# A change to a kernel

A Trainium2 kernel in Tile for eight cores. Each change is traced through the code before it is run; then its result is given, and at the end why.

## The inputs

From the reference program:

~~~python
D_MODEL = 1024
BATCH = 1
SEQ = 256
DEPTH = 2
ATT_HEADS = 8
ATT_KV_HEADS = 2
HEAD_DIM = 64
WINDOW = 128
ATT_BLOCK = 128
ATT_WIDTH = ATT_HEADS * HEAD_DIM
KV_WIDTH = ATT_KV_HEADS * HEAD_DIM
CONV_WIDTH = 512
CONV_K = 3
POOL_SIZES = (2, 4, 8, 16)
POOL_GROUP = 128
POOL_WIDTH = 512
SGU_GROUPS = 4
SGU_CHUNK = 128
SGU_WIDTH = 512
SGU_GROUP = SGU_WIDTH // SGU_GROUPS
N_BRANCH = 4
BRANCH_WIDTH = 512
IN_COLS = ATT_WIDTH + 2 * KV_WIDTH + 3 * CONV_WIDTH + POOL_WIDTH + 2 * SGU_WIDTH + N_BRANCH * D_MODEL
FFN_HIDDEN = 2816
N_EXPERTS = 8
TOP_K = 2
N_DENSE = (DEPTH + 1) // 2
N_MOE = DEPTH // 2
RMS_EPS = 1e-6
NEG_INF = -1e30
kernel_name = "hybrid_gated_multimixer_moe_trunk"
_drawn_inputs = setup_float32
def setup_float32(seed: int = 0) -> dict:
    key = jax.random.key(0)
    ks = jax.random.split(key, 24)
    nrm = lambda k, shape, scale: jax.random.normal(k, shape, jnp.float32) * scale
    gain = lambda k, shape: 1.0 + 0.05 * jax.random.normal(k, shape, jnp.float32)
    return {
        "x": nrm(ks[0], (BATCH, SEQ, D_MODEL), 1.0),
        "ln_mix_g": gain(ks[1], (DEPTH, D_MODEL)),
        "w_in": nrm(ks[2], (DEPTH, D_MODEL, IN_COLS), D_MODEL ** -0.5),
        "attn_sinks": nrm(ks[3], (DEPTH, ATT_HEADS), 1.0),
        "conv_w": nrm(ks[4], (DEPTH, CONV_K, CONV_WIDTH), CONV_K ** -0.5),
        "pool_w": nrm(ks[5], (DEPTH, len(POOL_SIZES), POOL_GROUP, POOL_GROUP), POOL_GROUP ** -0.5),
        "pool_scale": gain(ks[6], (DEPTH, POOL_WIDTH)),
        "sgu_w": nrm(ks[7], (DEPTH, SGU_GROUPS, SGU_CHUNK, SGU_CHUNK), SGU_CHUNK ** -0.5),
        "sgu_b": gain(ks[8], (DEPTH, SGU_GROUPS, SGU_CHUNK)),
        "w_branch": nrm(ks[9], (DEPTH, N_BRANCH, BRANCH_WIDTH, D_MODEL), BRANCH_WIDTH ** -0.5),
        "w_out": nrm(ks[10], (DEPTH, D_MODEL, D_MODEL), D_MODEL ** -0.5),
        "ln_ffn_g": gain(ks[11], (DEPTH, D_MODEL)),
        "dense_w_gate": nrm(ks[12], (N_DENSE, D_MODEL, FFN_HIDDEN), D_MODEL ** -0.5),
        "dense_w_up": nrm(ks[13], (N_DENSE, D_MODEL, FFN_HIDDEN), D_MODEL ** -0.5),
        "dense_w_down": nrm(ks[14], (N_DENSE, FFN_HIDDEN, D_MODEL), FFN_HIDDEN ** -0.5),
        "router_w": nrm(ks[15], (N_MOE, D_MODEL, N_EXPERTS), D_MODEL ** -0.5),
        "router_b": nrm(ks[16], (N_MOE, N_EXPERTS), 0.01),
        "moe_w_gate": nrm(ks[17], (N_MOE, N_EXPERTS, D_MODEL, FFN_HIDDEN), D_MODEL ** -0.5),
        "moe_w_up": nrm(ks[18], (N_MOE, N_EXPERTS, D_MODEL, FFN_HIDDEN), D_MODEL ** -0.5),
        "moe_w_down": nrm(ks[19], (N_MOE, N_EXPERTS, FFN_HIDDEN, D_MODEL), FFN_HIDDEN ** -0.5),
        "ln_final_g": gain(ks[20], (D_MODEL,)),
    }
def setup_float32(seed=0):
    import zlib
    import numpy as np
    out = dict(_drawn_inputs(seed))
    spreads = {}
    factors = {'attn_sinks': 2.871, 'router_b': 6.418}
    for name, (base, spread) in spreads.items():
        noise = np.random.default_rng([zlib.crc32(name.encode()), seed]).standard_normal(out[name].shape)
        drawn = base * np.exp(spread * noise) if base else spread * noise
        out[name] = __import__('jax').numpy.asarray(drawn.astype(out[name].dtype))
    for name, factor in factors.items():
        out[name] = (out[name] * factor).astype(out[name].dtype)
    return out
def setup_inputs():
    return {k: jnp.asarray(v).astype(jnp.bfloat16) for k, v in setup_float32(0).items()}
~~~

## The kernel

This version passes the check below. Parts that the changes do not touch are left out, as marked.

~~~python
import ml_dtypes
import numpy as np
import concourse.bass as bass
from concourse import mybir
F32 = mybir.dt.float32
BF = mybir.dt.bfloat16
ALU = mybir.AluOpType
ACTF = mybir.ActivationFunctionType
AX = mybir.AxisListType
D = 1024
S = 256
IN_COLS = 7936
COL_Q, COL_K, COL_V, COL_C, COL_P, COL_U, COL_SV, COL_G = 0, 512, 640, 768, 2304, 2816, 3328, 3840
# ... lines 14 to 20 stand in the diff
def input_shard_spec():
    return {
        "attn_sinks": (None, ALL),
        "conv_w": (None, None, ALL),
        "pool_w": (None, PAIR, None, "hbm"),
# ... lines 26 to 32 stand in the diff
        "dense_w_up": (None, None, ALL),
        "dense_w_down": (None, ALL, None),
        "moe_w_gate": (None, ALL, None, None),
        "moe_w_up": (None, ALL, None, None),
        "moe_w_down": (None, ALL, None, None),
    }
def _tables():
    p = np.arange(128)[:, None]
    f = np.arange(128)[None, :]
    ident = (p == f).astype(np.float32)
    neg = -1e30
    m_prev = np.where(f > p, 0.0, neg)
    m_cur = np.where(f <= p, 0.0, neg)
# ... lines 46 to 53 stand in the diff
    for w in (2, 4, 8, 16):
        cnt = np.minimum(t + 1, w)
# ... lines 56 to 62 stand in the diff
def kernel(tc, ins, outs):
    nc = tc.nc
    out = outs[0]
    pe, dve, act, pool_e, sp = nc.tensor, nc.vector, nc.scalar, nc.gpsimd, nc.sync
    pid = sp.partition_id()
    tab_np, bands_np, f32_np, sel_np = _tables()
    tab_d = nc.inline_tensor(tab_np, name="tab_c")
    bands_d = nc.inline_tensor(bands_np, name="bands_c")
    f32_d = nc.inline_tensor(f32_np, name="f32_c")
    sel_d = nc.inline_tensor(sel_np, name="sel_c")
# ... lines 73 to 75 left out
    with es:
        cst = es.enter_context(tc.sbuf_pool(name="cst", bufs=1))
        exch = es.enter_context(tc.sbuf_pool(name="exch", bufs=1))
        wts = es.enter_context(tc.sbuf_pool(name="wts", bufs=1))
        wk = es.enter_context(tc.sbuf_pool(name="wk", bufs=1))
        wk2 = es.enter_context(tc.sbuf_pool(name="wk2", bufs=2))
        ps = es.enter_context(tc.psum_pool(name="ps", bufs=1))
        cnt = [0]
        def T(pool, shape, dt=BF, name=None, tag=None, **kw):
            cnt[0] += 1
            nm = f"{name}_{cnt[0]}"
            return pool.tile(shape, dt, name=nm, tag=tag or nm, **kw)
        def mm(dt=F32, shape=None):
# ... lines 89 to 102 stand in the diff
        cc = es.enter_context(tc.collective(replica_groups=[list(range(8))],
                                            shared_outs=[r_br[:], r_mg[:], r_x[:], r_st[:], r_a2a[:]], sems=NSEM))
        nsem = [0]
        es.enter_context(tc.manual_schedule(engines={ET.PE, ET.DVE, ET.Activation, ET.Pool, ET.SP}))
        def send(dst, src, kind):
            sem = cc.sems[nsem[0]]
            nsem[0] += 1
            n = cc.remote_dma_broadcast_einops(dst, src, remote_sem=sem, **kind)
            return sem, n, dst
        def land(tok):
            cc.wait_inc(tok[0], tok[1], acquire=[tok[2]])
        SYNC = mybir.DependencyInfo(mybir.DependencyClass.Sync, mybir.DependencyReason.DATA)
        def load(out_, in_, gate=None):
            i = sp.dma_start(out=out_, in_=in_)
            if gate is not None:
                tc.add_manual_dep(i.ins, gate.ins.name, SYNC, reason="load order")
        def mul(out_, a, b):
            return dve.tensor_tensor(out=out_, in0=a, in1=b, op=ALU.mult)
        XT = 45056 + 19 * 4096
# ... lines 122 to 137 stand in the diff
            pass
        def mix_tiles():
# ... lines 140 to 147 stand in the diff
            src = ins["w_in"][l].rearrange("(k p) c -> p k c", p=128)
            def cols(dst, off, n):
                load(dst, src[:, :, bass.ds(off, n)], gate)
            cols(w.w1[:, :, 0:64], pid * 64 + COL_Q, 64)
            cols(w.w1[:, :, 128:192], (pid // 4) * 64 + COL_K, 64)
            cols(w.w1[:, :, 64:128], pid * 64 + COL_C, 64)
            cols(w.w1[:, :, 192:256], pid * 64 + (COL_C + 512), 64)
            cols(w.w2[:, :, 0:64], (pid // 4) * 64 + COL_V, 64)
            cols(w.w2[:, :, 64:192], (pid // 2) * 128 + COL_P, 128)
# ... lines 157 to 207 stand in the diff
        pool_e.memset(mhalf[:], -0.5)
        zpad = T(cst, [128, 258], name="zpad")
        pool_e.memset(zpad[:], 0.0)
        scrap = T(ps, [128, 512], F32, name="scrap", tag="scrap")
        def warm(n, after=None):
            for _ in range(n):
# ... lines 214 to 219 stand in the diff
            junk = T(wts, [128, D], name="junk", offset=XT + b * 2048)
            act.activation(junk[:], xin[:, b], ACTF.Square, accum_out=ssq[:, b:b + 1])
        for k in range(0, 8, 2):
            tp = mm(BF, [128, 1024])
            for kk in range(2):
                for b in range(2):
                    pe.transpose(tp[:, kk * 256 + b * 128:kk * 256 + b * 128 + 128],
                                 xin[:, b, (k + kk) * 128:(k + kk + 1) * 128], ident)
            for kk in range(2):
                if kk:
                    act.activation(x0g[:, k + kk], tp[:, kk * 256:kk * 256 + 256], ACTF.Copy,
                                   scale=gmixf[:, k + kk:k + kk + 1])
                else:
                    dve.tensor_scalar(out=x0g[:, k + kk], in0=tp[:, kk * 256:kk * 256 + 256],
                                      scalar1=gmixf[:, k + kk:k + kk + 1], scalar2=None, op0=ALU.mult)
        def make_rstd(ssq_ap, out_=None):
            r = out_ if out_ is not None else T(wk2, [128, 2], F32, name="rstd", tag="rstd")
# ... lines 237 to 248 left out
        def ssq_landed():
            s_ = T(wk2, [128, 2], F32, name="ssx", tag="ssx")
            dve.tensor_reduce(out=s_[:], in_=r_st[:].rearrange("p r b -> p b r"), axis=AX.X, op=ALU.add)
            return s_
        xres = T(cst, [128, 256], F32, name="xres")
        xresg = T(cst, [128, 256], F32, name="xresg")
        gowf = T(cst, [128, 4], F32, name="gowf")
        hgow = T(cst, [128, 4], F32, name="hgow")
        snkn = T(cst, [128, 2], F32, name="snkn")
        snkf = T(cst, [128, 2], F32, name="snkf")
        plsf = T(cst, [64, 2], F32, name="plsf")
        rbf = T(cst, [128, 8], F32, name="rbf")
        cvf = T(cst, [128, 2, 3], F32, name="cvf")
        diag = []
        wsT = []
        def layer_consts():
            dve.tensor_copy(snkf[:], snk[:])
# ... lines 266 to 302 stand in the diff
                for k in range(8):
                    pe.matmul(p[:, 0:256], lhsT=w.w1[:, k, i * 128:i * 128 + 128], rhs=xg[:, k, :],
                              start=(k == 0), stop=(k == 7))
                return p
            def vproj(b):
                p = mm()
                for k in range(8):
                    pe.matmul(p[:, 0:256], lhsT=xg[:, k, b * 128:b * 128 + 128], rhs=w.w2[:, k, :],
                              start=(k == 0), stop=(k == 7))
                return p
            if tok is None:
                rstd = make_rstd(ssq[:])
                rbc = make_rbc(rstd)
# ... lines 316 to 318 left out
            else:
                land(tok[0])
                land(tok[1])
                rstd = make_rstd(ssq_landed()[:])
                p1 = proj(0)
                p2 = proj(1)
                rbc = make_rbc(rstd)
            t1 = T(wk, [128, 256], name="t1", tag="t31")
# ... lines 327 to 333 stand in the diff
            sc = sm()
            pe.matmul(sc[:, 0:384], lhsT=ident, rhs=amask, start=True, stop=False)
            pe.matmul(sc[:, 0:128], lhsT=t1[0:64, 0:128], rhs=t2[0:64, 0:128], start=False, stop=False)
            pe.matmul(sc[:, 128:384], lhsT=t1[0:64, 128:256], rhs=t2[0:64, 0:256], start=False, stop=True)
            act.activation(vps[:, 0], pv0[:, 0:256], ACTF.Copy, scale=rstd[:, 0:1])
            mx = T(wk2, [128, 2], F32, name="mx", tag="mx")
            dve.reduce_max(out=mx[:, 0:1], in_=sc[:, 0:128], axis=AX.X)
            dve.reduce_max(out=mx[:, 1:2], in_=sc[:, 128:384], axis=AX.X)
            nm = T(wk2, [128, 2], F32, name="nm", tag="nm")
            dve.tensor_scalar(out=nm[:], in0=mx[:], scalar1=-0.125, scalar2=snkn[:, l:l + 1], op0=ALU.mult, op1=ALU.min)
            pr = T(wk, [128, 384], name="pr", tag="pr")
            sums = T(wk2, [128, 2], F32, name="sums", tag="sums")
            se = T(wk2, [128, 2], F32, name="se", tag="se")
            act.activation(pr[:, 0:128], sc[:, 0:128], ACTF.Exp, bias=nm[:, 0:1], scale=0.125, accum_out=sums[:, 0:1])
            act.activation(pr[:, 128:384], sc[:, 128:384], ACTF.Exp, bias=nm[:, 1:2], scale=0.125,
                           accum_out=sums[:, 1:2])
            act.activation(se[:], nm[:], ACTF.Exp, bias=snkf[:, l:l + 1], scale=1.0)
# ... lines 351 to 357 left out
            dve.tensor_scalar(out=prn[:, 128:384], in0=pr[:, 128:384], scalar1=sums[:, 1:2], scalar2=None,
                              op0=ALU.mult)
            act.activation(vps[:, 1], pv1[:, 0:256], ACTF.Copy, scale=rstd[:, 1:2])
            pool_e.tensor_tensor(out=zpad[64:128, 2:258], in0=t2[64:128], in1=t3[64:128], op=ALU.mult)
            pp = mm()
            pe.matmul(pp[:, 0:128], lhsT=vps[:, 0, 64:192], rhs=bands[:, 0:128], start=True, stop=True)
            pe.matmul(pp[:, 128:256], lhsT=vps[:, 0, 64:192], rhs=bands[:, 128:256], start=True, stop=False)
            tpp = sm(BF, [128, 1024])
            for i in range(3):
                pe.transpose(tpp[:, i * 128:i * 128 + 128], prn[:, i * 128:i * 128 + 128], ident)
            pT = T(wk, [128, 384], name="pT", tag="pT")
            act.copy(pT[:], tpp[:, 0:384])
            pe.matmul(pp[:, 128:256], lhsT=vps[:, 1, 64:192], rhs=bands[:, 256:384], start=False, stop=True)
            pl = T(wk, [128, 256], name="pl", tag="pl")
            dve.tensor_copy(pl[:], pp[:, 0:256])
            sg = mm()
# ... lines 374 to 380 stand in the diff
                pe.matmul(cp[64:128, 0:256], lhsT=diag[l][64:128, j], rhs=zpad[64:128, j:j + 256],
                          start=(j == 0), stop=(j == 2))
            o = sm()
            pe.matmul(o[0:64, 0:128], lhsT=vps[:, 0, 0:64], rhs=pT[:, 0:128], start=True, stop=True)
            pe.matmul(o[0:64, 128:256], lhsT=vps[:, 0, 0:64], rhs=pT[:, 128:256], start=True, stop=False)
# ... lines 386 to 436 stand in the diff
            return xs, tx, ts, gate
        wfg = T(wts, [128, 8, FH], name="wfg", offset=W_FFN)
        wfu = T(wts, [128, 8, FH], name="wfu", offset=W_FFN + 5632)
        wfd = T(wts, [128, 3, D], name="wfd", offset=W_FFN + 11264)
        def load_ffn_gu(gate):
            load(wfg[:], ins["dense_w_gate"][0].rearrange("(k p) c -> p k c", p=128), gate)
            load(wfu[:], ins["dense_w_up"][0].rearrange("(k p) c -> p k c", p=128), gate)
        def load_ffn_d(gate):
            load(wfd[:, 0:2], ins["dense_w_down"][0, 0:256].rearrange("(k p) c -> p k c", p=128), gate)
            load(wfd[0:96, 2], ins["dense_w_down"][0, 256:352], gate)
        ORDER = [6, 7, 8, 9, 10, 0, 1, 2, 3, 4, 5]
        wgu, wdn = {}, {}
        def load_gu(c, gate=None):
            pair = []
            for q, nm_ in enumerate(("moe_w_gate", "moe_w_up")):
                t = T(wts, [128, 8, 256], name="wgu", offset=WGU + (c * 2 + q) * 4096)
                load(t[:], ins[nm_][0, 0].rearrange("(k p) c -> p k c", p=128)[:, :, c * 256:c * 256 + 256], gate)
                pair.append(t)
            wgu[c] = pair
        def load_dn(c, gate=None):
            t = T(wts, [128, 2, D], name="wdn", offset=c * 4096)
            load(t[:], ins["moe_w_down"][0, 0, c * 256:c * 256 + 256].rearrange("(k p) c -> p k c", p=128), gate)
# ... lines 459 to 532 stand in the diff
            pe.transpose(tpx[:, b * 128:b * 128 + 128], xres[:, b * 128:b * 128 + 128], identf)
        dve.tensor_copy(xrt[:].rearrange("p b d -> p (b d)"), tpx[:, 0:256])
        land(tx)
        lgp = sm()
        for b in range(2):
            for k in range(8):
                pe.matmul(lgp[:, b * 8:b * 8 + 8], lhsT=r_x[:, k, b * 128:b * 128 + 128], rhs=rw[:, k],
                          start=(k == 0), stop=(k == 7))
# ... lines 541 to 550 stand in the diff
        ixf = T(wk, [128, 2, 2], F32, name="ixf")
        msk = T(wk, [128, 2, 8], name="msk")
        oh = T(wk, [128, 2, 8], F32, name="oh")
        cmb = T(wk, [128, 2, 8], F32, name="cmb")
        for b in range(2):
            dve.scalar_tensor_tensor(out=lg[:, b], in0=lgp[:, b * 8:b * 8 + 8], scalar=rstd[:, b:b + 1], in1=rbf[:],
                                     op0=ALU.mult, op1=ALU.add)
# ... lines 558 to 560 left out
            dve.max_index(out=ix[:, b], in_max=m8[:, b], in_values=lg[:, b])
        dve.tensor_copy(ixf[:], ix[:, :, 0:2])
        for b in range(2):
            dve.tensor_scalar(out=oh[:, b], in0=iota[:, 0:8], scalar1=ixf[:, b, 0:1], scalar2=None, op0=ALU.is_equal)
        for b in range(2):
            dve.scalar_tensor_tensor(out=msk[:, b], in0=iota[:, 0:8], scalar=ixf[:, b, 1:2], in1=oh[:, b],
                                     op0=ALU.is_equal, op1=ALU.add)
# ... lines 568 to 578 stand in the diff
            dve.scalar_tensor_tensor(out=posw[:, b], in0=pos[:, b * 8:b * 8 + 8], scalar=1.0, in1=sel[:], op0=ALU.mult,
                                     op1=ALU.mult, accum_out=po[:, b:b + 1])
        def gather_rows(c0, n):
            it = iotm[:, c0:c0 + n]
            pb = T(wk, [128, 2, n], name="pb", tag="pb")
            for b in range(2):
                dve.tensor_scalar(out=pb[:, b], in0=it, scalar1=po[:, b:b + 1], scalar2=None, op0=ALU.is_equal)
            hg = T(wk, [128, 8, n], name="hg", tag="hg")
            for k0 in (0, 4):
                q = mm()
                for k in range(4):
                    for b in range(2):
                        pe.matmul(q[:, k * n:k * n + n], lhsT=hn[:, b, k0 + k], rhs=pb[:, b], start=(b == 0),
                                  stop=(b == 1))
                if k0:
                    act.copy(hg[:, 4:8].rearrange("p k n -> p (k n)"), q[:, 0:4 * n])
# ... lines 595 to 598 left out
        def weights_of_combine():
# ... lines 600 to 607 left out
            act.activation(ew[:], dm[:], ACTF.Exp)
            w1t = T(wk, [128, 2], F32, name="w1t")
            dve.tensor_scalar(out=w1t[:], in0=ew[:], scalar1=2.0, scalar2=2.0, op0=ALU.mult, op1=ALU.add)
            dve.reciprocal(out=w1t[:], in_=w1t[:])
            mul(ew[:], ew[:], w1t[:])
            for b in range(2):
                dve.tensor_scalar(out=oh[:, b], in0=iota[:, 0:8], scalar1=ixf[:, b, 0:1], scalar2=w1t[:, b:b + 1],
                                  op0=ALU.is_equal, op1=ALU.mult)
                dve.tensor_scalar(out=cmb[:, b], in0=iota[:, 0:8], scalar1=ixf[:, b, 1:2], scalar2=ew[:, b:b + 1],
                                  op0=ALU.is_equal, op1=ALU.mult)
            dve.tensor_tensor(out=cmb[:], in0=cmb[:], in1=oh[:], op=ALU.add)
            return cmaxi
        def moe_pass(c0, n, ry, first):
            it = iotm[:, c0:c0 + n]
            hg = gather_rows(c0, n)
# ... lines 623 to 633 stand in the diff
                return pw
            def scatter_t(b, pw):
                tq = sm(BF, [128, 1024])
                for e in range(8):
                    pe.transpose(tq[0:n, e * 128:e * 128 + 128], pw[:, e, 0:n], ident)
                act.copy(pwT[0:n, b].rearrange("p e t -> p (e t)"), tq[0:n, :])
            pend = None
            nd = 0
            def down(hts, aa):
                nonlocal nd
                for i, (c, h) in enumerate(hts):
                    for y, o0 in ((y0, 0), (y1, 512)):
# ... lines 646 to 648 left out
            for gi, grp in enumerate(groups):
                hts = [(c, h) for c in grp for h in range(2)]
                pg, pu = mm(), mm()
# ... lines 652 to 673 left out
            ys = T(wk, [128, 8, 128], name="ys", tag="ys")
# ... lines 675 to 703 left out
        ts = send(r_st[:], fst[:], AG)
        tx = send(r_f, fs[:].rearrange("p b d -> p (b d)"), AG)
# ... lines 706 to 713 left out
~~~

## The check

Each version is built for the chip and then run in the instruction-level simulator with its race detector on. The run must end, and the outputs must be finite and agree with the reference within bounds. A version can fail by a data race, a semaphore race, a deadlock, NaN or inf, wrong values, a read of memory that it has not written, or a refusal by the build. The simulator fills memory that was never written with NaN and refuses most reads of bytes that still belong to an earlier tile. Tile gives a tile its slot at its first write; tiles of one tag take their slots in the order in which the code first writes them, while other ready work may be reordered; a deadlock over slots is found when the kernel is built.

## Change 1, to the kernel above

~~~diff
--- before.py
+++ after.py
@@ -14,7 +14,7 @@
 FH = 352
 EH = 2816
 NHT = 22
-CAP = 64
+CAP = 96
 EPS = 1e-6
 ALL = ("core_a", "core_b", "hbm")
 PAIR = ("core_a", "core_b")
@@ -26,7 +26,7 @@
         "pool_scale": (None, ALL),
         "sgu_w": (None, PAIR, None, None),
         "sgu_b": (None, PAIR, None),
-        "w_branch": (None, None, None, ALL),
+        "w_branch": (None, "hbm", None, PAIR),
         "w_out": (None, None, ALL),
         "ln_ffn_g": (None, ALL),
         "dense_w_gate": (None, None, ALL),
@@ -46,8 +46,7 @@
     amask = np.concatenate([m_cur, m_prev, m_cur], axis=1)
     upper = (p <= f).astype(np.float32)
     strict = (p < f).astype(np.float32)
-    ones = np.ones((128, 128), np.float32)
-    tab = np.concatenate([ident, amask, upper, strict, ones], axis=1)
+    tab = np.concatenate([ident, amask, upper, strict], axis=1)
     bands = []
     t = np.arange(256)[None, :]
     s = np.arange(256)[:, None]
@@ -56,7 +55,7 @@
         m = ((s <= t) & (s > t - w)) / cnt - (s == t)
         bands.append(np.concatenate([m[:128, :128], m[:128, 128:], m[128:, 128:]], axis=1))
     bands = np.concatenate(bands, axis=1)
-    f32 = np.concatenate([ident, ones, np.broadcast_to(np.arange(256)[None, :], (128, 256))], axis=1)
+    f32 = np.broadcast_to(np.arange(256)[None, :], (128, 256))
     sel = np.concatenate([np.broadcast_to(np.eye(8)[e][None, :], (128, 8)) for e in range(8)], axis=1)
     return (tab.astype(ml_dtypes.bfloat16), bands.astype(ml_dtypes.bfloat16),
             np.ascontiguousarray(f32, dtype=np.float32), np.ascontiguousarray(sel, dtype=np.float32))
@@ -89,14 +88,13 @@
             return T(ps, shape or [128, 512], dt, name="mm", tag="mm", bufs=4)
         def sm(dt=F32, shape=None):
             return T(ps, shape or [128, 512], dt, name="sm", tag="sm", bufs=2)
-        r_br = T(exch, [128, 8, 512], name="r_br")
-        r_mg = T(exch, [128, 8, 256], name="r_mg")
+        r_br = T(exch, [128, 8, 256], name="r_br")
+        r_mg = T(exch, [128, 2, 8, 256], name="r_mg")
         r_x = T(exch, [128, 8, 256], name="r_x")
         r_st = T(exch, [128, 8, 2], F32, name="r_st")
         r_a2a = T(exch, [128, 8, 256], name="r_a2a")
-        r_xt = r_a2a
-        r_y = r_mg[:].rearrange("p r f -> p (r f)")[:, 0:1024].rearrange("p (r f) -> p r f", r=8)
-        r_f = r_br[:].rearrange("p r f -> p (r f)")[:, 0:2048].rearrange("p (r f) -> p r f", r=8)
+        r_y = r_mg[:].rearrange("p i r f -> p (i r f)")[:, 0:1024].rearrange("p (r f) -> p r f", r=8)
+        r_f = r_br[:]
         AG = dict(repeat="R p f -> S p R f")
         A2A = dict(rearrange="R p S f -> S p R f")
         NSEM = 18
@@ -122,16 +120,17 @@
         xin = T(wts, [128, 2, D], name="xin", offset=XT + 4096)
         for b in range(2):
             load(xin[:, b], ins["x"][0, b * 128:b * 128 + 128])
-        tab = T(cst, [128, 896], name="tab")
-        ident, amask, upper, strict, ones = (tab[:, 0:128], tab[:, 128:512], tab[:, 512:640],
-                                             tab[:, 640:768], tab[:, 768:896])
+        tab = T(cst, [128, 768], name="tab")
+        ident, amask, upper, strict = tab[:, 0:128], tab[:, 128:512], tab[:, 512:640], tab[:, 640:768]
         act.dma_start(out=tab[:], in_=tab_d[:, :])
         gmix = T(cst, [128, 8], name="gmix")
         act.dma_start(out=gmix[:], in_=ins["ln_mix_g"][0].rearrange("(k p) -> p k", p=128),
                       allow_slow_non_contiguous=True)
-        tf = T(cst, [128, 512], F32, name="tf")
-        act.dma_start(out=tf[:], in_=f32_d[:, :])
-        identf, onesf, iota = tf[:, 0:128], tf[:, 128:256], tf[:, 256:512]
+        ones = T(cst, [128, 128], name="ones")
+        dve.memset(ones[:], 1.0)
+        onesf = T(cst, [128, 128], F32, name="onesf")
+        dve.memset(onesf[:], 1.0)
+        identf = T(cst, [128, 128], F32, name="identf")
         W_FFN = 24 * 1024 + 512
         WGU = 22 * 2048
         class MixW:
@@ -140,8 +139,8 @@
             w = MixW()
             w.w1 = T(wts, [128, 8, 384], name="w1", offset=0)
             w.w2 = T(wts, [128, 8, 256], name="w2", offset=6144)
-            w.w3 = T(wts, [128, 8, 4, 128], name="w3", offset=10240)
-            w.wb = T(wts, [128, 2, 8, 128], name="wb", offset=18432)
+            w.w3 = T(wts, [128, 8, 2, 256], name="w3", offset=10240)
+            w.wb = T(wts, [128, 8, 256], name="wb", offset=18432)
             w.wo = T(wts, [128, 8, 128], name="wo", offset=22528)
             return w
         def load_proj(w, l, gate=None):
@@ -157,51 +156,57 @@
             cols(w.w2[:, :, 192:256], pid * 64 + COL_SV, 64)
             cols(w.w1[:, :, 320:384], pid * 64 + (COL_C + 1024), 64)
             cols(w.w1[:, :, 256:320], pid * 64 + COL_U, 64)
-        def load_gates(w, l, gate=None):
+        def load_gates(w, l, j, gate=None):
             src = ins["w_in"][l].rearrange("(k p) c -> p k c", p=128)
-            for n in range(4):
-                load(w.w3[:, :, n, :], src[:, :, bass.ds(pid * 128 + (COL_G + n * 1024), 128)], gate)
+            load(w.w3[:, :, j, :],
+                 src[:, :, bass.ds((pid % 2) * 2048 + (pid // 2) * 256 + (COL_G + j * 1024), 256)], gate)
         def load_branch(w, l, gate=None):
-            for n in range(4):
-                load(w.wb[64 * (n % 2):64 * (n % 2) + 64, n // 2],
-                     ins["w_branch"][l, n].rearrange("(r p) c -> p r c", p=64), gate)
+            for j in range(2):
+                load(w.wb[64 * j:64 * j + 64], ins["w_branch"][l, j].rearrange("(r p) c -> p r c", p=64), gate)
         def load_out(w, l, gate=None):
             load(w.wo[:], ins["w_out"][l].rearrange("(k p) c -> p k c", p=128), gate)
         mw0 = mix_tiles()
         load_proj(mw0, 0)
-        load_gates(mw0, 0)
+        load_gates(mw0, 0, 0)
+        load_gates(mw0, 0, 1)
         load_branch(mw0, 0)
         load_out(mw0, 0)
-        apid = act.partition_id()
+        ppid = pool_e.partition_id()
+        snk = T(cst, [128, 2], name="snk")
+        pool_e.dma_start(out=snk[:], in_=ins["attn_sinks"].rearrange("l h -> h l").broadcast_to([128, 2]),
+                         allow_slow_non_contiguous=True)
+        convw = T(cst, [128, 2, 3], name="convw")
+        pool_e.dma_start(out=convw[64:128], in_=ins["conv_w"].rearrange("l j c -> c l j"),
+                         allow_slow_non_contiguous=True)
+        sgw = T(cst, [128, 2, 128], name="sgw")
+        pool_e.dma_start(out=sgw[:], in_=ins["sgu_w"].rearrange("l g t s -> t (l g) s"))
+        sgb = T(cst, [1, 2, 128], name="sgb")
+        pool_e.dma_start(out=sgb[:], in_=ins["sgu_b"].rearrange("l g t -> g l t"))
+        bands = T(cst, [128, 384], name="bands")
+        pool_e.dma_start(out=bands[:], in_=bands_d[:, bass.ds((ppid // 2) * 384, 384)])
+        plw = T(cst, [128, 2, 64], name="plw")
+        pool_e.dma_start(out=plw[:], in_=ins["pool_w"].rearrange("l g c d -> c (l g) d"))
+        pls = T(cst, [64, 2], name="pls")
+        pool_e.dma_start(out=pls[:], in_=ins["pool_scale"].rearrange("l c -> c l"), allow_slow_non_contiguous=True)
         xown = T(cst, [128, 2, 128], name="xown")
-        act.dma_start(out=xown[:], in_=ins["x"][0].rearrange("(b p) d -> p b d", p=128)[:, :, bass.ds(apid * 128, 128)])
-        bands = T(cst, [128, 384], name="bands")
-        act.dma_start(out=bands[:], in_=bands_d[:, bass.ds((apid // 2) * 384, 384)])
-        convw = T(cst, [128, 2, 3], name="convw")
-        act.dma_start(out=convw[64:128], in_=ins["conv_w"].rearrange("l j c -> c l j"), allow_slow_non_contiguous=True)
-        snk = T(cst, [128, 2], name="snk")
-        act.dma_start(out=snk[:], in_=ins["attn_sinks"].rearrange("l h -> h l").broadcast_to([128, 2]),
-                      allow_slow_non_contiguous=True)
-        sgw = T(cst, [128, 2, 128], name="sgw")
-        act.dma_start(out=sgw[:], in_=ins["sgu_w"].rearrange("l g t s -> t (l g) s"))
-        sgb = T(cst, [1, 2, 128], name="sgb")
-        act.dma_start(out=sgb[:], in_=ins["sgu_b"].rearrange("l g t -> g l t"))
-        plw = T(cst, [128, 2, 64], name="plw")
-        act.dma_start(out=plw[:], in_=ins["pool_w"].rearrange("l g c d -> c (l g) d"))
-        pls = T(cst, [64, 2], name="pls")
-        act.dma_start(out=pls[:], in_=ins["pool_scale"].rearrange("l c -> c l"), allow_slow_non_contiguous=True)
         gow = T(cst, [128, 4], name="gow")
-        act.dma_start(out=gow[:, 0:2], in_=ins["ln_ffn_g"].rearrange("l p -> p l"), allow_slow_non_contiguous=True)
-        act.dma_start(out=gow[:, 2:3], in_=ins["ln_mix_g"][1:2].rearrange("l p -> p l")[bass.ds(apid * 128, 128)],
-                      allow_slow_non_contiguous=True)
         sel = T(cst, [128, 8], F32, name="sel")
-        act.dma_start(out=sel[:], in_=sel_d[:, bass.ds(apid * 8, 8)])
         rw = T(cst, [128, 8, 8], name="rw")
-        act.dma_start(out=rw[:], in_=ins["router_w"][0].rearrange("(k p) e -> p k e", p=128))
         rb = T(cst, [128, 8], name="rb")
-        act.dma_start(out=rb[:], in_=ins["router_b"].broadcast_to([128, 8]))
         gfin = T(cst, [128, 128], name="gfin")
-        act.dma_start(out=gfin[:], in_=ins["ln_final_g"][None, :][:, bass.ds(apid * 128, 128)].broadcast_to([128, 128]))
+        iota = T(cst, [128, 256], F32, name="iota")
+        def late_params(gate):
+            load(xown[:], ins["x"][0].rearrange("(b p) d -> p b d", p=128)[:, :, bass.ds(pid * 128, 128)], gate)
+            sp.dma_start(out=gow[:, 0:2], in_=ins["ln_ffn_g"].rearrange("l p -> p l"), allow_slow_non_contiguous=True)
+            sp.dma_start(out=gow[:, 2:3], in_=ins["ln_mix_g"][1:2].rearrange("l p -> p l")[bass.ds(pid * 128, 128)],
+                         allow_slow_non_contiguous=True)
+        def router_params(gate):
+            load(sel[:], sel_d[:, bass.ds(pid * 8, 8)], gate)
+            load(rw[:], ins["router_w"][0].rearrange("(k p) e -> p k e", p=128), gate)
+            load(rb[:], ins["router_b"].broadcast_to([128, 8]), gate)
+            load(gfin[:], ins["ln_final_g"][None, :][:, bass.ds(pid * 128, 128)].broadcast_to([128, 128]), gate)
+            load(iota[:], f32_d[:, :], gate)
+        late_params(None)
         negid = T(cst, [128, 128], name="negid")
         iotm = T(cst, [128, 256], F32, name="iotm")
         mhalf = T(cst, [128, 2], F32, name="mhalf")
@@ -214,6 +219,7 @@
                 pe.matmul(scrap[:], lhsT=ident, rhs=tab[:, 128:640], start=True, stop=True)
         gmixf = T(cst, [128, 8], F32, name="gmixf")
         dve.tensor_copy(gmixf[:], gmix[:])
+        dve.tensor_copy(identf[:], ident)
         ssq = T(cst, [128, 2], F32, name="ssq")
         x0g = T(wts, [128, 8, 256], name="x0g", offset=XT + 8192)
         for b in range(2):
@@ -266,37 +272,39 @@
             dve.tensor_scalar(out=snkn[:], in0=snk[:], scalar1=-1.0, scalar2=None, op0=ALU.mult)
             dve.tensor_copy(cvf[64:128], convw[64:128])
             dve.tensor_copy(plsf[:], pls[:])
-            dve.tensor_copy(gowf[:, 0:3], gow[:, 0:3])
-            dve.tensor_scalar(out=hgow[:, 0:3], in0=gow[:, 0:3], scalar1=0.5, scalar2=None, op0=ALU.mult)
-            dve.tensor_copy(rbf[:], rb[:])
+            tp_ = sm(BF, [128, 1024])
+            for l in range(2):
+                pe.transpose(tp_[:, l * 128:128 + l * 128], sgw[:, l], ident)
+            for l in range(2):
+                w = T(cst, [128, 128], name="wsT")
+                mul(w[:], tp_[:, l * 128:128 + l * 128], upper)
+                wsT.append(w)
+                dg = T(cst, [128, 3, 64], name="cdiag")
+                for j in range(3):
+                    pool_e.tensor_scalar(out=dg[64:128, j], in0=tab[64:128, 64:128], scalar1=cvf[64:128, l, j:j + 1],
+                                         scalar2=None, op0=ALU.mult)
+                diag.append(dg)
+        def residual_consts():
             tp_ = sm(BF, [128, 1024])
             for b in range(2):
                 pe.transpose(tp_[:, b * 128:b * 128 + 128], xown[:, b], ident)
-            for l in range(2):
-                pe.transpose(tp_[:, 256 + l * 128:384 + l * 128], sgw[:, l], ident)
+            dve.tensor_copy(gowf[:, 0:3], gow[:, 0:3])
+            dve.tensor_scalar(out=hgow[:, 0:3], in0=gow[:, 0:3], scalar1=0.5, scalar2=None, op0=ALU.mult)
             dve.tensor_copy(xres[:], tp_[:, 0:256])
             dve.tensor_scalar(out=xresg[:], in0=xres[:], scalar1=gowf[:, 0:1], scalar2=None, op0=ALU.mult)
-            for l in range(2):
-                w = T(cst, [128, 128], name="wsT")
-                mul(w[:], tp_[:, 256 + l * 128:384 + l * 128], upper)
-                wsT.append(w)
-                dg = T(cst, [128, 3, 64], name="cdiag")
-                for j in range(3):
-                    dve.tensor_scalar(out=dg[64:128, j], in0=tab[64:128, 64:128], scalar1=cvf[64:128, l, j:j + 1],
-                                      scalar2=None, op0=ALU.mult)
-                diag.append(dg)
         def router_consts():
+            dve.tensor_copy(rbf[:], rb[:])
             dve.tensor_scalar(out=negid[:], in0=ident, scalar1=-1024.0, scalar2=None, op0=ALU.mult)
-            dve.tensor_scalar(out=iotm[:], in0=iota, scalar1=-1024.0, scalar2=None, op0=ALU.add)
+            dve.tensor_scalar(out=iotm[:], in0=iota[:], scalar1=-1024.0, scalar2=None, op0=ALU.add)
         def send_stats(sqsrc):
             sq = T(wk, [128, 256], name="sq", tag="sq")
             act.activation(sq[:], sqsrc, ACTF.Square)
             p = sm()
             for b in range(2):
-                pe.matmul(p[:, b:b + 1], lhsT=sq[:, b * 128:b * 128 + 128], rhs=tab[:, 768:769], start=True, stop=True)
+                pe.matmul(p[:, b:b + 1], lhsT=sq[:, b * 128:b * 128 + 128], rhs=ones[:, 0:1], start=True, stop=True)
             st = T(wk, [128, 2], F32, name="st", tag="st")
-            dve.tensor_copy(st[:], p[:, 0:2])
-            return send(r_st[:], st[:], AG)
+            gate = dve.tensor_copy(st[:], p[:, 0:2])
+            return send(r_st[:], st[:], AG), gate
         def mixer(l, xg, tok, w, first_consts, loads):
             def proj(i):
                 p = mm()
@@ -327,7 +335,20 @@
             t2 = T(wk, [128, 256], name="t2", tag="t32")
             t3 = T(wk, [128, 256], name="t3", tag="t33")
             vps = T(wk, [128, 2, 256], name="vps", tag="vps")
-            ybr = T(wk, [128, 2, 256], name="ybr", tag="ybr")
+            ybr = T(wk, [128, 4, 2, 256], name="ybr", tag="ybr")
+            th = T(wk, [128, 2, 2, 256], name="th", tag="ys")
+            gall = T(wk, [128, 2, 2, 256], F32, name="gall", tag="hn")
+            mall = T(wk, [128, 2, 2, 256], F32, name="mall", tag="pwT")
+            def gates(j):
+                p = mm()
+                for i in range(2):
+                    for k in range(8):
+                        pe.matmul(p[:, i * 256:i * 256 + 256], lhsT=w.w3[:, k, j, i * 128:i * 128 + 128],
+                                  rhs=xg[:, k, :], start=(k == 0), stop=(k == 7))
+                g = gall[:, j]
+                for i in range(2):
+                    mul(g[:, i], p[:, i * 256:i * 256 + 256], rbc[:])
+                act.activation(th[:, j], g, ACTF.Tanh, scale=0.5)
             mul(t1[:], p1[:, 0:256], rbc[:])
             mul(t2[:], p2[:, 0:256], rbc[:])
             pv0 = vproj(0)
@@ -374,7 +395,7 @@
             for b in range(2):
                 pe.matmul(sg[0:64, b * 128:b * 128 + 128], lhsT=vps[:, b, 192:256], rhs=wsT[l][:], start=True,
                           stop=False)
-                pe.matmul(sg[0:64, b * 128:b * 128 + 128], lhsT=tab[0:1, 768:832], rhs=sgb[0:1, l], start=False,
+                pe.matmul(sg[0:64, b * 128:b * 128 + 128], lhsT=ones[0:1, 0:64], rhs=sgb[0:1, l], start=False,
                           stop=True)
             cp = mm()
             for j in range(3):
@@ -386,51 +407,52 @@
             pe.matmul(o[0:64, 128:256], lhsT=vps[:, 1, 0:64], rhs=pT[:, 256:384], start=False, stop=True)
             pq = mm()
             pe.matmul(pq[0:64, 0:256], lhsT=plw[:, l], rhs=pl[:], start=True, stop=True)
-            mul(ybr[64:128, 1], sg[0:64, 0:256], t3[0:64])
-            mul(ybr[64:128, 0], cp[64:128, 0:256], t1[64:128])
-            last = act.copy(ybr[0:64, 0], o[0:64, 0:256])
-            act.activation(ybr[0:64, 1], pq[0:64, 0:256], ACTF.Copy, scale=plsf[:, l:l + 1])
-            tb = send(r_br[:], ybr[:].rearrange("p n t -> p (n t)"), AG)
+            mul(ybr[64:128, 0, 1], sg[0:64, 0:256], t3[0:64])
+            mul(ybr[64:128, 0, 0], cp[64:128, 0:256], t1[64:128])
+            act.activation(ybr[0:64, 0, 1], pq[0:64, 0:256], ACTF.Copy, scale=plsf[:, l:l + 1])
+            last = act.copy(ybr[0:64, 0, 0], o[0:64, 0:256])
+            dve.tensor_copy(ybr[64:128, 1:4].rearrange("p s n t -> p s (n t)"),
+                            ybr[64:128, 0:1].rearrange("p s n t -> p s (n t)").broadcast_to([64, 3, 512]))
+            dve.tensor_copy(ybr[0:64, 1:4].rearrange("p s n t -> p s (n t)"),
+                            ybr[0:64, 0:1].rearrange("p s n t -> p s (n t)").broadcast_to([64, 3, 512]))
+            tm = []
+            tb = send(r_br[:], ybr[:].rearrange("p s n t -> p (s n) t"), A2A)
             loads[0](last)
-            th = T(wk, [128, 4, 256], name="th", tag="th")
-            for n in range(4):
-                p = mm()
-                for k in range(8):
-                    pe.matmul(p[:, 0:256], lhsT=w.w3[:, k, n], rhs=xg[:, k, :], start=(k == 0), stop=(k == 7))
-                g = T(wk2, [128, 256], name="g", tag="g")
-                mul(g[:], p[:, 0:256], rbc[:])
-                act.activation(th[:, n], g[:], ACTF.Tanh, scale=0.5)
+            for j in range(2):
+                gates(j)
+            if tok is None:
+                residual_consts()
             land(tb)
-            ups = [mm() for _ in range(4)]
-            for h in range(2):
+            for i in range(2):
+                ups = [mm(), mm()]
                 for r in range(8):
-                    for n in (2 * h, 2 * h + 1):
-                        lo = 64 * (n % 2)
-                        pe.matmul(ups[n][:, 0:256], lhsT=w.wb[lo:lo + 64, h, r],
-                                  rhs=r_br[lo:lo + 64, r, h * 256:h * 256 + 256],
-                                  start=(r == 0), stop=(r == 7))
-            ms = T(wk, [128, 4, 256], F32, name="ms", tag="pwT")
-            for n in range(4):
-                dve.scalar_tensor_tensor(out=ms[:, n], in0=th[:, n], scalar=1.0, in1=ups[n][:, 0:256], op0=ALU.add,
-                                         op1=ALU.mult)
-                if n in (1, 2):
-                    dve.tensor_tensor(out=ms[:, n], in0=ms[:, n - 1], in1=ms[:, n], op=ALU.add)
-            mg = T(wk, [128, 256], name="mg", tag="mg")
-            last = dve.tensor_tensor(out=mg[:], in0=ms[:, 2], in1=ms[:, 3], op=ALU.add)
-            tm = send(r_mg[:], mg[:], AG)
+                    for j in range(2):
+                        pe.matmul(ups[j][:, 0:256],
+                                  lhsT=w.wb[64 * j:64 * j + 64, r, i * 128:i * 128 + 128],
+                                  rhs=r_br[64 * j:64 * j + 64, r], start=(r == 0), stop=(r == 7))
+                ms = mall[:, i]
+                for j in range(2):
+                    dve.scalar_tensor_tensor(out=ms[:, j], in0=th[:, j, i], scalar=1.0, in1=ups[j][:, 0:256],
+                                             op0=ALU.add, op1=ALU.mult)
+                mg = T(wk2, [128, 256], name="mg", tag="mg")
+                last = dve.tensor_tensor(out=mg[:], in0=ms[:, 0], in1=ms[:, 1], op=ALU.add)
+                tm.append(send(r_mg[:, i], mg[:], AG))
+            warm(5)
             loads[1](last)
-            land(tm)
             p = mm()
-            for r in range(8):
-                pe.matmul(p[:, 0:256], lhsT=w.wo[:, r], rhs=r_mg[:, r], start=(r == 0), stop=(r == 7))
+            for i in range(2):
+                land(tm[i])
+                for r in range(8):
+                    pe.matmul(p[:, 0:256], lhsT=w.wo[:, 2 * (r // 2) + i], rhs=r_mg[:, i, r],
+                              start=(i == 0 and r == 0), stop=(i == 1 and r == 7))
             return p
         def new_x(src, gcol, nextg):
             xs = T(wk, [128, 256], name="xs", tag="xs")
-            gate = dve.scalar_tensor_tensor(out=xs[:], in0=src, scalar=hgow[:, gcol:gcol + 1], in1=xresg[:],
+            dve.scalar_tensor_tensor(out=xs[:], in0=src, scalar=hgow[:, gcol:gcol + 1], in1=xresg[:],
                                             op0=ALU.mult, op1=ALU.add)
             tx = send(r_x[:], xs[:], AG)
             dve.scalar_tensor_tensor(out=xres[:], in0=src, scalar=0.5, in1=xres[:], op0=ALU.mult, op1=ALU.add)
-            ts = send_stats(xres[:])
+            ts, gate = send_stats(xres[:])
             if nextg is not None:
                 dve.tensor_scalar(out=xresg[:], in0=xres[:], scalar1=gowf[:, nextg:nextg + 1], scalar2=None,
                                   op0=ALU.mult)
@@ -459,74 +481,78 @@
             wdn[c] = t
         p = mixer(0, x0g, None, mw0, True, (load_ffn_gu, load_ffn_d))
         xs, tx, ts, gate = new_x(p[:, 0:256], 0, 2)
-        router_consts()
         mw1 = mix_tiles()
         load_proj(mw1, 1, gate)
-        load_gates(mw1, 1, gate)
+        router_params(gate)
         land(tx)
         land(ts)
         rstd = make_rstd(ssq_landed()[:])
         act_t = []
         rbc = None
+        dacc = [T(ps, [128, 512], F32, name="dacc", tag="y0"), scrap, None, None]
+        def ffn_down(h):
+            n = 128 if h < 2 else 96
+            for j in range(8):
+                pe.matmul(dacc[j // 2][:, (j % 2) * 256:(j % 2) * 256 + 256],
+                          lhsT=wfd[0:n, h, j * 128:j * 128 + 128], rhs=act_t[h][0:n], start=(h == 0 and j % 2 == 0),
+                          stop=(h == 2 and j % 2 == 1))
         for h in range(3):
             n = 128 if h < 2 else 96
-            pg, pu = mm(), mm()
-            for k in range(8):
-                pe.matmul(pg[0:n, 0:256], lhsT=wfg[:, k, h * 128:h * 128 + n], rhs=r_x[:, k], start=(k == 0),
-                          stop=(k == 7))
-            for k in range(8):
-                pe.matmul(pu[0:n, 0:256], lhsT=wfu[:, k, h * 128:h * 128 + n], rhs=r_x[:, k], start=(k == 0),
-                          stop=(k == 7))
+            pgu = mm()
+            pg, pu = pgu[0:n, 0:256], pgu[0:n, 256:512]
+            for dst, wf in ((pg, wfg), (pu, wfu)):
+                for k in range(8):
+                    pe.matmul(dst, lhsT=wf[:, k, h * 128:h * 128 + n], rhs=r_x[:, k], start=(k == 0), stop=(k == 7))
             if rbc is None:
                 rbc = make_rbc(rstd)
             gs = T(wk2, [128, 256], F32, name="gs", tag="gs")
-            mul(gs[0:n], pg[0:n, 0:256], rbc[0:n])
+            mul(gs[0:n], pg, rbc[0:n])
             tt = T(wk2, [128, 256], F32, name="tt", tag="mt")
             act.activation(tt[0:n], gs[0:n], ACTF.Tanh, scale=0.5)
+            us = T(wk2, [128, 256], F32, name="us", tag="g")
+            mul(us[0:n], pu, rbc[0:n])
             dve.scalar_tensor_tensor(out=tt[0:n], in0=tt[0:n], scalar=1.0, in1=gs[0:n], op0=ALU.add, op1=ALU.mult)
             a = T(wk, [128, 256], name="a", tag=f"act{h}")
-            mul(a[0:n], tt[0:n], pu[0:n, 0:256])
+            mul(a[0:n], tt[0:n], us[0:n])
             act_t.append(a)
+        dacc[2:4] = [sm(), sm()]
+        for h in range(3):
+            ffn_down(h)
         snd = T(wts, [128, 8, 256], name="snd", offset=XT + 4096)
-        for j in range(8):
-            p = mm()
-            for h in range(3):
-                n = 128 if h < 2 else 96
-                pe.matmul(p[:, 0:256], lhsT=wfd[0:n, h, j * 128:j * 128 + 128], rhs=act_t[h][0:n], start=(h == 0),
-                          stop=(h == 2))
+        for j in range(4):
+            d_ = snd[:, 2 * j:2 * j + 2].rearrange("p j t -> p (j t)")
             if j % 2:
-                gate = act.copy(snd[:, j], p[:, 0:256])
+                gate = act.copy(d_, dacc[j][:])
             else:
-                dve.tensor_copy(snd[:, j], p[:, 0:256])
+                dve.tensor_copy(d_, dacc[j][:])
         ta = send(r_a2a[:], snd[:], A2A)
-        load_branch(mw1, 1, gate)
+        warm(5)
+        load_gates(mw1, 1, 0, gate)
         land(ta)
         p = mm()
         for r in range(8):
             pe.matmul(p[:, 0:256], lhsT=ident, rhs=r_a2a[:, r], start=(r == 0), stop=(r == 7))
-        yt = T(wk2, [128, 256], F32, name="yt", tag="gs")
-        mul(yt[:], p[:, 0:256], rbc[:])
-        xs, tx, ts, gate = new_x(yt[:], 2, 1)
+        warm(5)
+        xs, tx, ts, gate = new_x(p[:, 0:256], 2, 1)
+        load_gates(mw1, 1, 1, gate)
+        load_branch(mw1, 1, gate)
         load_out(mw1, 1, gate)
         load_gu(ORDER[0], gate)
         load_gu(ORDER[1], gate)
+        router_consts()
         def after_br(g):
+            load_gu(ORDER[2], g)
             load_dn(ORDER[0], g)
+        def after_mg(g):
             load_dn(ORDER[1], g)
-        def after_mg(g):
-            load_gu(ORDER[2], g)
         p = mixer(1, r_x, (tx, ts), mw1, False, (after_br, after_mg))
         xs, tx, ts, gate = new_x(p[:, 0:256], 1, None)
         for i in range(3, 11):
             load_gu(ORDER[i], gate)
-            load_dn(ORDER[i - 1], gate)
+            if i < 10:
+                load_dn(ORDER[i - 1], gate)
+        load_dn(ORDER[9], gate)
         load_dn(ORDER[10], gate)
-        tp_ = sm(BF, [128, 1024])
-        for b in range(2):
-            pe.transpose(tp_[:, b * 128:b * 128 + 128], xs[:, b * 128:b * 128 + 128], ident)
-        xt = T(wk, [128, 256], name="xt", tag="xt")
-        dve.tensor_copy(xt[:], tp_[:, 0:256])
-        tt_ = send(r_xt[:], xt[:], AG)
         xrt = T(wk, [128, 2, 128], F32, name="xrt")
         tpx = sm()
         for b in range(2):
@@ -541,10 +567,12 @@
         land(ts)
         rstd = T(wk, [128, 2], F32, name="rstdm")
         make_rstd(ssq_landed()[:], rstd)
-        land(tt_)
         hn = T(wk, [128, 2, 8, 128], name="hn")
         for b in range(2):
-            act.activation(hn[:, b], r_xt[:, :, b * 128:b * 128 + 128], ACTF.Copy, scale=rstd[:, b:b + 1])
+            tp_ = mm(BF, [128, 1024])
+            for k in range(8):
+                pe.transpose(tp_[:, k * 128:k * 128 + 128], r_x[:, k, b * 128:b * 128 + 128], ident)
+            act.activation(hn[:, b].rearrange("p k d -> p (k d)"), tp_[:], ACTF.Copy, scale=rstd[:, b:b + 1])
         lg = T(wk, [128, 2, 8], F32, name="lg")
         m8 = T(wk, [128, 2, 8], F32, name="m8")
         ix = T(wk, [128, 2, 8], mybir.dt.uint32, name="ix")
@@ -568,11 +596,11 @@
         pos = sm()
         pe.matmul(pos[:, 0:8], lhsT=negid[:], rhs=msk[:, 0], start=True, stop=False)
         pe.matmul(pos[:, 0:8], lhsT=strict, rhs=msk[:, 0], start=False, stop=True)
-        pe.matmul(pos[:, 8:16], lhsT=ones, rhs=msk[:, 0], start=True, stop=False)
+        pe.matmul(pos[:, 8:16], lhsT=ones[:], rhs=msk[:, 0], start=True, stop=False)
         pe.matmul(pos[:, 8:16], lhsT=negid[:], rhs=msk[:, 1], start=False, stop=False)
         pe.matmul(pos[:, 8:16], lhsT=strict, rhs=msk[:, 1], start=False, stop=True)
-        pe.matmul(pos[:, 16:24], lhsT=ones, rhs=msk[:, 0], start=True, stop=False)
-        pe.matmul(pos[:, 16:24], lhsT=ones, rhs=msk[:, 1], start=False, stop=True)
+        pe.matmul(pos[:, 16:24], lhsT=ones[:], rhs=msk[:, 0], start=True, stop=False)
+        pe.matmul(pos[:, 16:24], lhsT=ones[:], rhs=msk[:, 1], start=False, stop=True)
         posw = T(wk, [128, 2, 8], F32, name="posw")
         po = T(wk, [128, 2], F32, name="po")
         for b in range(2):
@@ -623,11 +651,12 @@
             y0 = T(ps, [128, 512], F32, name="y0", tag="y0")
             y1 = scrap if first else T(ps, [128, 512], F32, name="y1", tag="scrap")
             pwT = T(wk, [128, 2, 8, 128], name="pwT", tag="pwT")
+            pws = T(wk, [128, 2, 8, CAP], name="pws", tag="ybr")
             groups = [ORDER[i:i + 2] for i in range(0, 11, 2)]
             side = []
             cnt_ = None
             def scatter_weights(b):
-                pw = T(wk2, [128, 8, CAP], name="pw", tag="pw")
+                pw = pws[:, b]
                 for e in range(8):
                     dve.tensor_scalar(out=pw[:, e, 0:n], in0=it, scalar1=posm[:, b, e:e + 1],
                                       scalar2=cmb[:, b, e:e + 1], op0=ALU.is_equal, op1=ALU.mult)
~~~

### Trace

1. Hunks in order.
   - `CAP` goes from 64 to 96. `w_branch` is sharded as ("hbm" on the branch, PAIR on the columns).
   - `tab` loses its ones block, and `f32` keeps only the iota.
   - `r_br` becomes [128,8,256] and `r_mg` [128,2,8,256]. `r_xt` goes. `r_y` and `r_f` are re-sliced.
   - `ones`, `onesf`, `identf` and `iota` become tiles of their own.
   - `w3`, `wb` and their loads are reshaped. Parameter DMAs move to Pool and SP.
   - `layer_consts` is split by a new `residual_consts`, and the `cdiag` work moves to Pool.
   - In the mixer, `ybr` has four copies sent by A2A. Gates are computed for two branches of 256 columns, and two `tm` sends replace one.
   - The FFN uses one bank for gate and up, and four `dacc` banks.
   - `hn` is built by transposing `r_x`. `pw` becomes `pws` in tag "ybr".

2. Which branch does each core hold? `load_gates` reads `(pid % 2) * 2048 + (pid // 2) * 256 + (COL_G + j * 1024)`. Core 0, j=0 gives branch 0, columns 0..255. Core 5, j=1 gives 3840+2048+512+1024, which is branch 3, columns 512..767. Core 7, j=1 ends at 3840+2048+768+1024+256 = 7936 = IN_COLS. `pool_w` is sharded PAIR for the group and "hbm" for the half, matching `pid // 2` and `pid % 2`. The new `w_branch` shard therefore gives branches 2*(pid%2)+j and the same 256 columns. `wb[64*j:64*j+64]` takes [64,8,256] from [512,256], so the shapes agree.

3. Does the A2A deliver that branch? `ybr[...,0,0]` holds attention in rows 0:64 and conv in 64:128. `[...,0,1]` holds pool and SGU. The view `(s n)` gives destination S the slice n = S%2. Core 5 gets pool in rows 0:64 and SGU in 64:128, which are branches 2 and 3. The matmul reads rows 64*j with `wb` rows 64*j. The two `dve.tensor_copy` lines fill s=1..3 from s=0 after both engines have written it; input and output are disjoint and on the same partitions. All eight destinations are defined.

4. Out projection: rank r, half i carries columns (r//2)*256 + i*128. The code uses `w.wo[:, 2 * (r // 2) + i]`: r=0,i=0 is block 0; r=5,i=1 is block 5; r=7,i=1 is block 7. The even and odd ranks of a pair sum the branch halves. Start is set once and stop once, so the group is sound.

5. Can a remote write overtake a reader?
   - `r_x`: mixer 1 gates read it after the `tb` send. The next `r_x` send follows `land(tm[1])`, and every core's `mg` needs `th` from both `gates(j)` calls, so those reads are finished.
   - `r_br`: the second A2A follows all cores' `tm[1]`, hence their last `ups`.
   - `r_mg`: its readers finish before `tx`, which every core lands before the next use, `r_y` included.
   - `r_st`: `snd` needs `rbc`, hence the earlier read. In mixer 1, `vps` needs `rstd` before `tb`.
   Each overwrite is behind an all-core landing.

6. Semaphores: visible sends are mixer 3, new_x 2, FFN 1, new_x 2, mixer 3, new_x 2, which is 13, plus two at the end. NSEM is 18, leaving three for the MoE passes. The pass loop is left out. Passes of 96, 96 and 64 cover 256 tokens and take exactly three; the old count was 12 with four passes of 64. The numbers fit.

7. PSUM banks: mm 4, sm 2, scrap 1, y0 1, total 8. `dacc` uses y0, scrap and two sm tiles.
   - Does the half-bank start lose data? At h=0, j=0 start clears the bank's bits. j=1 has start False and overwrites columns 256..511, whose bits are clear. At h=1 both add. At h=2, j=7 stops. By the Trainium skill's PSUM page, a matmul without first_mm overwrites where the bit is clear and adds where it is set, so the sums hold.
   - In `pgu` the `pu` start comes after the `pg` group is complete, and data survives the clearing of bits.
   - The `pg` read is written after the `pu` matmuls, and Tile serialises the accesses of two engines to one bank of one tile. The same holds for `gates`.
   - `warm(5)` after the FFN rewrites `scrap` only behind the ACT copy of `dacc[1]`.

8. Slot cycles: the mm order in the mixer tail is pp, sg, cp, pq, two gates, two `ups`, two `ups`, p. Every reuse four later waits on a DVE or ACT read already issued that needs nothing later from PE. The sm tile of `residual_consts` waits for `tpp`, freed by `act.copy(pT)`. `dacc[2:4]` wait for tiles of statistics and, possibly, `make_rbc` (left out). `th` in "ys" and `mall` in "pwT" are dead before their other users, and `ybr` is dead before `pws` takes tag "ybr". `gall` uses "hn", while the tile `hn` has a numbered tag, so they do not meet.

9. Weight offsets: `w3` 10240..18432, `wb` ..22528, `wo` ..24576. `load_dn(6)` starts at 24576, past `wo`, over the dead `wfg`. `load_gu(8)` ends at 118784, below XT = 122880. Later loads from offset 0 follow mixer 1. Nothing live is covered.

10. First writes. `identf` is copied from `ident` after the `tab` DMA. `onesf` and `ones` are memset. `iota` and `rb` are loaded in `router_params` before `router_consts`. `xown` and `gow` are loaded before `residual_consts`, which runs before `new_x`. The `cdiag` operands on Pool are SBUF only, which the skill's GPSIMD restriction on PSUM permits.

11. Is the FFN scale kept? `yt` with `rbc` is gone, but `us` now multiplies `pu` by `rbc`, so both factors are normalised once. `hn` from transposed `r_x` keeps the (k, d) order.

12. CAP 96: `q` uses 4*96 = 384 of 512 columns, and `tq[0:96]` fits. Visible SBUF growth is about 3.7 KB; the total cannot be formed. `pe.transpose(..., identf)` now passes a tile without `[:]`; whether the builder takes it, and whether left-out lines still name `apid` or `tf`, is not printed.

13. No printed line yields a fault. The riskiest new access is the A2A slice of `ybr`, closed by `p (s n) t` selecting n = S%2, with `r_br` reuse behind `land(tm[i])`. A build refusal over space or the bare `identf` remains the main doubt. The forecast is a pass.

Verdict before the run: it passes the check (chance of passing: 73 in 100).

### Result

The version passed the check.

## Why change 1 passed

A near version deadlocked:

~~~text
concourse.bass_interp.DeadlockException: Deadlock detected!
Tile dacc_115_539 (needed by I-631, InstMatmult from kernel.py::496) is waiting for a slot of tag 'scrap' of pool 'ps' (bufs=1); all of that tag's slots are held by scrap_35_187.
If the tiles on a line above must be live at the same time, raise bufs= for their tag or give some of them another tag.
Core 0, ins I-632, InstMatmult from kernel.py::496 deadlocked waiting for instruction I-631, InstMatmult from kernel.py::496 to start in instruction I-632
Core 0, ins I-633, InstMatmult from kernel.py::496 deadlocked waiting for instruction I-632, InstMatmult from kernel.py::496 to start in instruction I-633
[cut]
~~~

From that version to this one:

~~~diff
--- before.py
+++ after.py
@@ -425,13 +425,14 @@
             land(tb)
             for i in range(2):
-                ups = mm()
+                ups = [mm(), mm()]
                 for r in range(8):
                     for j in range(2):
-                        pe.matmul(ups[:, j * 256:j * 256 + 256],
+                        pe.matmul(ups[j][:, 0:256],
                                   lhsT=w.wb[64 * j:64 * j + 64, r, i * 128:i * 128 + 128],
                                   rhs=r_br[64 * j:64 * j + 64, r], start=(r == 0), stop=(r == 7))
                 ms = mall[:, i]
-                dve.scalar_tensor_tensor(out=ms, in0=th[:, :, i], scalar=1.0,
-                                         in1=ups[:].rearrange("p (j t) -> p j t", j=2), op0=ALU.add, op1=ALU.mult)
+                for j in range(2):
+                    dve.scalar_tensor_tensor(out=ms[:, j], in0=th[:, j, i], scalar=1.0, in1=ups[j][:, 0:256],
+                                             op0=ALU.add, op1=ALU.mult)
                 mg = T(wk2, [128, 256], name="mg", tag="mg")
                 last = dve.tensor_tensor(out=mg[:], in0=ms[:, 0], in1=ms[:, 1], op=ALU.add)
@@ -489,11 +490,11 @@
         act_t = []
         rbc = None
-        dacc = [T(ps, [128, 512], F32, name="dacc", tag=t, **kw) for t, kw in
-                (("y0", {}), ("scrap", {}))] + [None, None]
+        dacc = [T(ps, [128, 512], F32, name="dacc", tag="y0"), scrap, None, None]
         def ffn_down(h):
             n = 128 if h < 2 else 96
             for j in range(8):
                 pe.matmul(dacc[j // 2][:, (j % 2) * 256:(j % 2) * 256 + 256],
-                          lhsT=wfd[0:n, h, j * 128:j * 128 + 128], rhs=act_t[h][0:n], start=(h == 0), stop=(h == 2))
+                          lhsT=wfd[0:n, h, j * 128:j * 128 + 128], rhs=act_t[h][0:n], start=(h == 0 and j % 2 == 0),
+                          stop=(h == 2 and j % 2 == 1))
         for h in range(3):
             n = 128 if h < 2 else 96
~~~

The easiest place to break is the second bank of the FFN accumulators. `scrap` is one tile under tag `scrap` of a pool with bufs=1. It stays in use after the FFN: `warm(5)` follows the `snd` copies, and `y1 = scrap if first` follows in the MoE pass. Tile frees a slot only when all accessors of its tile are done.

The near version asked for a second tile under `("scrap", {})`. The message says `dacc_115_539`, needed by I-631, waits for the slot that `scrap_35_187` holds. That slot comes free only after PE instructions written later, and I-632 already waits for I-631. The passing line `dacc = [T(ps, [128, 512], F32, name="dacc", tag="y0"), scrap, None, None]` takes the existing tile, so no second slot of tag `scrap` is requested. The later `warm(5)` is then an ordinary overwrite behind the copy of `dacc[1]`.

The same hunk keeps the sums right. With `start=(h == 0 and j % 2 == 0)` each bank is cleared once. The near version's `start=(h == 0)` would also start at odd j, clearing the even half's written-bits. By the Trainium skill's PSUM page, h=1 would then overwrite that half and lose h=0 (not run, hidden by the deadlock). The first hunk removes the same kind of fault from `ups`: there two interleaved sums shared one bank and each started at `r == 0`, so the start at j=1 would have made j=0 lose its r=0 term.

On a chip. No chip run of this version is shown, and a pass in the simulator leaves that open.

The trace in hindsight. Step 7 covers the place where the near version broke, with its eight banks and one start per `dacc` bank, although step 13 named the A2A slice of `ybr` as the riskiest access. It lists "scrap" among the `dacc` tiles and orders `warm(5)` behind the ACT copy, but never asks whether `dacc[1]` opens a second tile under that tag, and step 8's slot check omits it; the deadlock risk was therefore closed only in part. One detail in step 7 is incomplete: "At h=2, j=7 stops"; `j % 2 == 1` stops j=1, 3, 5 and 7, one per bank, so j=1 in the bank being traced. Step 6's 13 sends, two at the end and 18 slots recount correctly, but the three passes are inferred from a left-out loop. Step 12's 3.7 KB recounts to 3712 bytes. The result settles its doubts over space, bare `identf` and removed names.

To carry over. When a change reuses a PSUM bank whose bufs=1 tag is held by a tile with later uses, check whether it takes that tile itself or requests a new one under the tag; when two sums are open in the same bank and quadrant at once, check that no matmul but the first issued there starts.
